# A change to a kernel

A Trainium2 kernel in raw Bass. Each change is traced through the code before it is run; then its result is given, and at the end why.

## The inputs

From the reference program:

~~~python
D_MODEL = 1024
BATCH = 1
SEQ = 256
DEPTH = 2
CHUNK = 64
N_META = 16
Q_BLOCK = 128
EPS = 1e-6
ROPE_THETA = 10000.0
RET_HEADS = 4
RET_QK_DIM = 128
RET_V_DIM = 128
RET_QK_W = RET_HEADS * RET_QK_DIM
RET_WIDTH = RET_HEADS * RET_V_DIM
MLA_HEADS = 4
MLA_NOPE = 128
MLA_ROPE = 64
MLA_V = 128
MLA_Q_RANK = 256
MLA_KV_RANK = 128
MLA_WIDTH = MLA_HEADS * MLA_V
MIX_WIDTH = RET_WIDTH + MLA_WIDTH
IN_SIZES = (RET_QK_W, RET_QK_W, RET_WIDTH, RET_WIDTH, MLA_Q_RANK, MLA_KV_RANK, MLA_ROPE)
D_IN = sum(IN_SIZES)
IN_SPLITS = tuple(int(s) for s in np.cumsum(IN_SIZES)[:-1])
D_FF = 3584
N_EXPERTS = 8
TOP_K = 2
N_DENSE = (DEPTH + 1) // 2
N_MOE = DEPTH // 2
kernel_name = "hybrid_retention_mla_moe_chunk_causal"
_drawn_inputs = setup_inputs
def setup_inputs(seed: int = 0) -> dict:
    key = jax.random.key(seed)
    ks = jax.random.split(key, 24)
    f32 = jnp.float32
    def nrm(k, shape, fan_in):
        return jax.random.normal(k, shape, f32) * (fan_in ** -0.5)
    def gain(k, shape):
        return 1.0 + 0.02 * jax.random.normal(k, shape, f32)
    return {
        "x": jax.random.normal(ks[0], (BATCH, SEQ, D_MODEL), f32),
        "meta_tokens": jax.random.normal(ks[1], (N_META, D_MODEL), f32),
        "attn_norm": gain(ks[2], (DEPTH, D_MODEL)),
        "w_in": nrm(ks[3], (DEPTH, D_MODEL, D_IN), D_MODEL),
        "q_norm": gain(ks[4], (DEPTH, MLA_Q_RANK)),
        "w_uq": nrm(ks[5], (DEPTH, MLA_Q_RANK, MLA_HEADS * (MLA_NOPE + MLA_ROPE)), MLA_Q_RANK),
        "kv_norm": gain(ks[6], (DEPTH, MLA_KV_RANK)),
        "w_ukv": nrm(ks[7], (DEPTH, MLA_KV_RANK, MLA_HEADS * (MLA_NOPE + MLA_V)), MLA_KV_RANK),
        "ret_out_gain": gain(ks[8], (DEPTH, RET_WIDTH)),
        "mla_out_gain": gain(ks[9], (DEPTH, MLA_WIDTH)),
        "w_out": nrm(ks[10], (DEPTH, MIX_WIDTH, D_MODEL), MIX_WIDTH),
        "ffn_norm": gain(ks[11], (DEPTH, D_MODEL)),
        "dense_w_gate": nrm(ks[12], (N_DENSE, D_MODEL, D_FF), D_MODEL),
        "dense_w_up": nrm(ks[13], (N_DENSE, D_MODEL, D_FF), D_MODEL),
        "dense_w_down": nrm(ks[14], (N_DENSE, D_FF, D_MODEL), D_FF),
        "router_w": nrm(ks[15], (N_MOE, D_MODEL, N_EXPERTS), D_MODEL),
        "moe_w_gate": nrm(ks[16], (N_MOE, N_EXPERTS, D_MODEL, D_FF), D_MODEL),
        "moe_w_up": nrm(ks[17], (N_MOE, N_EXPERTS, D_MODEL, D_FF), D_MODEL),
        "moe_w_down": nrm(ks[18], (N_MOE, N_EXPERTS, D_FF, D_MODEL), D_FF),
        "final_norm": gain(ks[19], (D_MODEL,)),
    }
def setup_inputs(seed=0):
    import zlib
    import numpy as np
    out = dict(_drawn_inputs(seed))
    spreads = {}
    factors = {'ret_out_gain': 4.641, 'final_norm': 8.163, 'q_norm': 3.572, 'ffn_norm': 3.396}
    for name, (base, spread) in spreads.items():
        noise = np.random.default_rng([zlib.crc32(name.encode()), seed]).standard_normal(out[name].shape)
        drawn = base * np.exp(spread * noise) if base else spread * noise
        out[name] = __import__('jax').numpy.asarray(drawn.astype(out[name].dtype))
    for name, factor in factors.items():
        out[name] = (out[name] * factor).astype(out[name].dtype)
    return out
~~~

## The kernel

This version passes the check below. Parts that the changes do not touch are left out, as marked.

~~~python
from contextlib import ExitStack
import numpy as np
import concourse.bass as bass
from concourse import mybir
F32 = mybir.dt.float32
F32R = mybir.dt.float32r
I32 = mybir.dt.int32
ALU = mybir.AluOpType
ACT = mybir.ActivationFunctionType
AX = mybir.AxisListType
P = 128
D = 1024
DK = D // P
META = 16
FRAMES = 256
# ... lines 16 to 20 left out
ROPE = 64
SCALE = (P + ROPE) ** -0.5
DFF = 3584
EXPERTS = 8
CAP = 96
TOK = 32
TILES_OF = CAP // TOK
SMALL = CAP - TOK
LIGHT = range(TILES_OF - SMALL // TOK, TILES_OF)
# ... lines 30 to 54 left out
FF_GROUPS = 4
FQ = DFF // (4 * FF_GROUPS)
FF_TILES = 4 * FQ // P
UP_UNITS, DOWN_UNITS = DK // 2, FF_TILES * D // BIG_UNIT
EXPERT_UNITS = FF_GROUPS * (UP_UNITS + DOWN_UNITS)
ROUNDS = -(-FRAMES // CAP)
PASSES = ROUNDS * EXPERTS
# ... lines 62 to 105 left out
PIECES = [(0, slice(j * 512, (j + 1) * 512), j, j == 3) for j in range(4)]
PIECES += [(1, slice(j * 1024, (j + 1) * 1024), 3, j == 1) for j in range(2)]
# ... lines 108 to 114 left out
def build(nc, stream, experts, h0, gains, router_w, fnorm, consts, out):
    with ExitStack() as ctx:
        def sb(name, shape, dt=F32):
            return ctx.enter_context(nc.sbuf_tensor(name, shape, dt))
        def sem(name):
            return ctx.enter_context(nc.semaphore(name))
# ... lines 121 to 139 left out
        trig = sb("trig", [P, 2 * D])
# ... lines 141 to 162 left out
        hn_rows = nc.dram_tensor("hn_rows", (FRAMES, D), F32).ap()
        acc_rows = nc.dram_tensor("acc_rows", (FRAMES, D), F32).ap()
# ... lines 165 to 188 left out
        rows = scratch[:, LATE_AT:LATE_AT + 2 * D].rearrange("p (t d) -> p t d", t=2)
        assert at[0] >= LATE_AT + 2 * D
        ht_flat = carve(FF_GROUPS * TILES_OF * FQ + TOK)
        ht = ht_flat[:, 0:FF_GROUPS * TILES_OF * FQ].rearrange("p (b s c) -> p b s c", b=FF_GROUPS, s=TILES_OF)
        row_quarters = ht_flat[:, TILES_OF * FQ:TILES_OF * FQ + 2 * D].rearrange("p (t d) -> p t d", t=2)
        assert at[0] >= GAIN_AT
        gain_row = carve(D)
# ... lines 196 to 203 left out
        fin = carve3(2, 4)
# ... lines 205 to 207 left out
        zeros = scratch[:, GAIN_AT:GAIN_AT + 2 * D].rearrange("p (t d) -> p t d", t=2)
        acc = trig[:, :].rearrange("p (t d) -> p t d", t=2)
        h_flat = hT[:, :, :].rearrange("p k t -> p (k t)")
        xt = h_flat[:, 0:TILES_OF * DK * TOK].rearrange("p (s c) -> p s c", s=TILES_OF)
        a_moe = h_flat[:, TILES_OF * DK * TOK:TILES_OF * (DK * TOK + FQ)].rearrange("p (s c) -> p s c", s=TILES_OF)
        G = h_flat[:, TILES_OF * (DK * TOK + FQ):TILES_OF * (DK * TOK + FQ) + 2 * CAP].rearrange("p (t s) -> p t s", t=2)
        moe_slots = [moe_pairs[i // 2][:, i % 2 * BIG_UNIT:(i % 2 + 1) * BIG_UNIT] for i in MOE_PLACES]
        back = moe_slots[0][:, 0:2 * D].rearrange("p (t d) -> p t d", t=2)
        fn_sb, graded = moe_slots[0][:, 2 * D:3 * D], moe_slots[0][:, 3 * D:3 * D + 512]
        res = moe_slots[1][:, 0:2 * D].rearrange("p (t d) -> p t d", t=2)
        into_tokens = moe_slots[1][:, 2 * D:2 * D + TILES_OF * FRAMES].rearrange("p (s n) -> p s n", s=TILES_OF)
        y_last = moe_slots[1][:, 2 * D + TILES_OF * FRAMES:2 * D + TILES_OF * (FRAMES + 256)].rearrange("p (s n) -> p s n", s=TILES_OF)
        banks = ctx.enter_context(nc.psum_tensor("bank", [P, 8, 512], F32))
        bank = [banks[:, i, :] for i in range(8)]
# ... lines 222 to 231 left out
        const_in, fn_in, out_stored = sem("const_in"), sem("fn_in"), sem("out_stored")
# ... lines 233 to 245 left out
        link_sem = sem("vector_link")
        lg_done, sel_ready, pos_done = sem("lg_done"), sem("sel_ready"), sem("pos_done")
        gexp_in, gexp_out = sem("gexp_in"), sem("gexp_out")
        tok_done, tok_free = sem("tok_done"), sem("tok_free")
        rounds_ready, order_ready = sem("rounds_ready"), sem("order_ready")
        e_gu, e_silu, e_af, total_done = sem("e_gu"), sem("e_silu"), sem("e_af"), sem("total_done")
        ht_ready, y_done, y_free = sem("ht_ready"), sem("y_done"), sem("y_free")
        ye_ready, sc_out, acc_added = sem("ye_ready"), sem("sc_out"), sem("acc_added")
        g_ready, gt_done, xg_ready = sem("g_ready"), sem("gt_done"), sem("xg_ready")
        table_set, table_out, table_link, pair_set, slot_out, table_in = (
            sem("table_set"), sem("table_out"), sem("table_link"), sem("pair_set"), sem("slot_out"), sem("table_in"))
        ranked, gates_in = sem("ranked"), sem("gates_in")
        gates_ready, hn_out, rows_in, rows_set = sem("gates_ready"), sem("hn_out"), sem("rows_in"), sem("rows_set")
        acc_out, acc_in, back_zero, back_added = sem("acc_out"), sem("acc_in"), sem("back_zero"), sem("back_added")
        norm_set = sem("norm_set")
        fsq, fstd, res_ready = sem("final_squares"), sem("final_std"), sem("res_ready")
# ... lines 262 to 267 stand in the diff
        def angles(c):
            return trig[:, c:c + L]
        def gain(c):
            return g_sb[:, c:c + 1]
        def slot(unit):
            return ring[:, slot_of(unit), :]
        def w_hi(n):
            return w_pairs[:, PAIR_AT[n % HSLOTS], :]
        def w_lo(n):
            return w_pairs[:, PAIR_AT[n % HSLOTS] + 1, :]
        def arrived(eng, unit):
            eng.wait_ge(slot_in[slot_of(unit)], 16 * (unit // SLOTS + 1 + (unit == MOVED)))
        def split(eng, unit):
            n = SPLIT_OF[unit]
            eng.wait_ge(split_lo, n + 1)
# ... lines 283 to 301 left out
        def _(sp):
# ... lines 303 to 310 left out
            for n, (u, c, i, end) in enumerate(PIECES):
                sp.dma_start(ring[:, u, c], stream[u, :, c]).then_inc(slot_in[u] if end else first_in[i], 16)
                if n < 4:
                    sp.dma_start(hT[:, 2 * n:2 * n + 2, :], h0[:, 2 * n:2 * n + 2, :]).then_inc(x_in[n], 16)
# ... lines 315 to 350 left out
            def load_two(it, e, j):
                sp.wait_ge(w_used, it * EXPERT_UNITS + (MOE_SPLIT + 2 * j + 2 - MOE_SLOTS))
# ... lines 353 to 360 left out
            def load_expert(it, e):
                for j in range(EXPERT_UNITS // 2):
                    load_two(it, e, j)
            def load_last(it, e):
                for j in range(ALONE // 2):
                    load_two(it, e, j)
                for m in range(ALONE, EXPERT_UNITS):
                    if m % 2 == 0:
                        sp.wait_ge(w_used, it * EXPERT_UNITS + (MOE_SPLIT + m - MOE_SLOTS + 2))
# ... lines 370 to 374 left out
            def ordered(n):
                return sp.value_load(order_sb[0:1, n, :], min_val=1, max_val=EXPERTS - 1)
            load_first()
            sp.wait_ge(order_ready, 1)
            with sp.Fori(1, EXPERTS - 1) as n:
                load_expert(n, ordered(n))
            sp.wait_ge(rounds_ready, 1)
            rounds = sp.value_load(rounds_sb[0:1, 0:1], min_val=1, max_val=ROUNDS)
            with sp.If(rounds > 1):
                load_expert(EXPERTS - 1, ordered(EXPERTS - 1))
                for r in range(1, ROUNDS):
                    load_expert(r * EXPERTS, 0)
                    with sp.Fori(1, EXPERTS if r < ROUNDS - 1 else EXPERTS - 1) as n:
                        load_expert(r * EXPERTS + n, ordered(n))
            with sp.Else():
# ... lines 390 to 400 stand in the diff
            nc.gpsimd.memset(eps_sb[:], EPS).then_inc(ones_set, 1)
            nc.gpsimd.memset(nmx[:], 0.0).then_inc(ones_set, 1)
            nc.gpsimd.memset(sums[:], 1.0).then_inc(ones_set, 1)
            nc.gpsimd.memset(STy[:, :, :], 0.0).then_inc(meta_zero, 1)
            pool.wait_ge(gains_in, 16)
            pool.wait_ge(rw_in, 16)
            g = g_sb[:, G_FFN + DK:G_FFN + 2 * DK].unsqueeze(2).to_broadcast([P, DK, EXPERTS])
            nc.gpsimd.tensor_tensor(rw_gain[:, :, :], rw_sb[:, :, :], g, ALU.mult).then_inc(rw_ready, 1)
            nc.gpsimd.iota(slot_sb[:, 0, :, 0:1], [[0, SLOT_COLS]], base=FRAMES, channel_multiplier=1).then_inc(table_set, 1)
            nc.gpsimd.memset(slot_sb[:, 0, :, 1:3], 0).then_inc(table_set, 1)
            for t in range(2):
                nc.gpsimd.iota(tok_pair[:, 2 * t:2 * t + 2, 0:1], [[0, 2]], base=t * P, channel_multiplier=1).then_inc(table_set, 1)
            nc.gpsimd.memset(slot_norm[:, 0:1, :], 1.0).then_inc(table_set, 1)
            pool.wait_ge(table_set, 5)
            pool.dma_start(slot_rows.rearrange("(c n) w -> c n w", c=CAP), slot_sb[0:CAP, 0, :, :]).then_inc(table_out, 16)
# ... lines 416 to 425 left out
            def pick(dst, tmp, hot, values):
                step(nc.gpsimd.tensor_tensor(tmp, hot, values, ALU.mult))
                step(nc.gpsimd.tensor_tensor(tmp[:, :, 0:4], tmp[:, :, 0:4], tmp[:, :, 4:8], ALU.add))
                step(nc.gpsimd.tensor_tensor(tmp[:, :, 0:2], tmp[:, :, 0:2], tmp[:, :, 2:4], ALU.add))
                step(nc.gpsimd.tensor_tensor(dst, tmp[:, :, 0:1], tmp[:, :, 1:2], ALU.add))
# ... lines 431 to 444 left out
            step(nc.gpsimd.tensor_tensor(place, place, at_pass[:, :].unsqueeze(1).to_broadcast([P, 2, EXPERTS]), ALU.add))
# ... lines 446 to 449 left out
            step(nc.gpsimd.tensor_tensor(slot_up, slot_f, slot_up, ALU.add))
            step(nc.gpsimd.tensor_tensor(slot_up, slot_up, slot_up2, ALU.add))
# ... lines 452 to 466 left out
            for q in range(4):
                pool.dma_start(slot_sb[TOK * q:TOK * (q + 1), :, :, :],
                               slot_rows.rearrange("(s t n) w -> t s n w", s=TILES_OF, t=TOK)).then_inc(table_in, 16)
            pool.wait_ge(table_in, 64)
            step(nc.gpsimd.tensor_copy(row_f[:, :, :].unsqueeze(3), slot_sb[:, :, :, 0:1]))
            step(nc.gpsimd.tensor_scalar(row_f[:, :, :], row_f[:, :, :], 4.0, col(C_QUARTER, 1), ALU.mult, ALU.add))
# ... lines 473 to 491 left out
            def add_rows(n):
                for s in range(TILES_OF):
                    pool.wait_ge(ye_ready, TILES_OF * n + s + 1)
                    pool.indirect_dma_start(
                        out=acc_quarters, out_offset=bass.IndirectOffsetOnAxis(ap=row_of[:, s, n:n + 1], axis=0),
                        in_=ye[:, s, :], in_offset=None, bounds_check=4 * FRAMES - 1, oob_is_err=False, compute_op=ALU.add).then_inc(acc_out, 16)
# ... lines 498 to 504 left out
            def take_back(count):
                pool.wait_ge(w_used, MOE_SPLIT + EXPERT_UNITS * (count - 1) + MOE_SLOTS + 1)
                pool.dma_start(fn_sb, fnorm[:, 0, :]).then_inc(fn_in, 16)
# ... lines 508 to 519 left out
        def _(pe):
# ... lines 521 to 529 left out
            def turn(dst, src, inc=None):
                n = src.shape[0]
                return release(nc.tensor.transpose(dst, src, ident[0:n, 0:n]), inc)
# ... lines 533 to 542 left out
            def attention(layer):
# ... lines 544 to 550 left out
                def proj(name, unit, half):
                    dst = rot_bank(name)
                    c = slice(first_of(name, layer), L)
                    early = layer == 0 and unit == 1 and half == 0
# ... lines 555 to 557 left out
                    w = [x.rearrange("p (k c) -> p k c", k=DK)[:, :, half * P:(half + 1) * P] for x in parts_of]
# ... lines 559 to 563 left out
                    if half:
                        used_up.append((w_used, 1))
                def proj_first(names):
# ... lines 567 to 571 left out
                    for k in range(DK):
# ... lines 573 to 577 left out
                        for half in range(2):
                            mm3(dst[half], [x[:, k, half * P:(half + 1) * P] for x in w], row(2 * layer, k),
# ... lines 580 to 600 left out
                def latent_scores():
# ... lines 602 to 604 left out
                    for t, (c0, n) in enumerate(parts_of):
                        for h in range(HEADS):
                            d = bank[SCORE_BANKS[h]][0:TILES[t][1], c0:c0 + n]
                            release(nc.tensor.matmul(d, tok_rows(qn[:, h, :], t), kn[:, h, 0:n], start=t == 0, stop=False,
                                                     skip_group_check=True), None)
                    for t, (c0, n) in enumerate(parts_of):
                        for h in range(HEADS):
                            d = bank[SCORE_BANKS[h]][0:TILES[t][1], c0:c0 + n]
                            x = slice(64 * (h % 2), 64 * (h % 2) + 64)
                            release(nc.tensor.matmul(d, tok_rows(qpe[x, h // 2, :], t), kpe[x, 0:n], start=False, stop=True,
                                                     skip_group_check=True), sc_done if t == len(parts_of) - 1 else None)
# ... lines 616 to 643 left out
                def weigh(name, u, vals):
# ... lines 645 to 654 left out
                    c = slice(h * P, (h + 1) * P)
# ... lines 656 to 665 left out
                def spread(name):
# ... lines 667 to 669 left out
                    q = slice(32 * h, 32 * h + 32)
# ... lines 671 to 727 left out
                def wo(d, heads, last):
                    w = [x.rearrange("p (k c) -> p k c", k=DK)[:, :, (d % 2) * P:(d % 2 + 1) * P]
                         for x in split(pe, u0 + U_WO + d // 2)]
                    for k in heads:
# ... lines 732 to 736 left out
                        inc = wo_done if last and k == 3 else mla_read if (d, k) == (DK - 1, DK - 1) else None
                        mm3(bank[(d + 4) % 8][:, p0:L], [x[:, k, :] for x in w], m, k == 4, last and k == 3, inc)
                    if last and d % 2:
# ... lines 740 to 786 left out
            def dense():
                def gate_up(c):
                    for j, kind in enumerate("gu"):
# ... lines 790 to 795 left out
                        for k0, k1 in GROUPS if first else [(0, DK)]:
                            if first:
                                pe.wait_ge(row_ready, DK + k1)
                            for f in range(2):
                                for k in range(k0, k1):
                                    last = f == 1 and k == DK - 1
                                    mm3(bank[2 * j + f][:, 0:L], [x[:, k, f * P:(f + 1) * P] for x in w],
                                        row(1, k), k == 0, k == DK - 1, (gu_done if j else g_done) if last else None)
# ... lines 804 to 832 left out
            def gather_first():
                pe.wait_ge(g_ready, 1)
                for half in range(2):
                    pe.wait_ge(gained_ready, 2 * half + 2)
                    for i in range(4):
                        for t in range(2):
                            d = 4 * half + i
                            mm(bank[7 - half][:, i * CAP:(i + 1) * CAP], rows[:, t, d * P:(d + 1) * P], G[:, t, :], t == 0, t == 1,
                               gt_done if i == 3 and t == 1 else None)
                pe.wait_ge(tok_free, 4)
            def expert(it, last=False, tiles=range(TILES_OF), first=False):
                def arrival(key):
                    m = MOE_POS[key]
                    alone = (first and m < MOE_SLOTS) or (last and m >= ALONE)
                    if m % 2 == 0:
                        pe.wait_ge(moe_in[m % MOE_SLOTS], it * (16 * EXPERT_UNITS // MOE_SLOTS) + 16 * (m // MOE_SLOTS + 1))
# ... lines 849 to 851 left out
                def both(s):
                    return s + 1 if s == tiles[0] else 1
                def up(g):
                    if first and g == 1:
                        pe.wait_ge(order_ready, 1)
                    if g == 0:
                        pe.wait_ge(xg_ready, it * TILES_OF + TILES_OF)
                    for k in range(DK):
                        if k % 2 == 0:
                            w = arrival(("w", g, k // 2)).rearrange("p (j q c) -> p j q c", j=2, q=4)
                        for s in tiles:
                            if k == 0 and TILES_OF * g + s >= 5:
                                pe.wait_ge(e_af, it * (FF_GROUPS * TILES_OF) + TILES_OF * g + s - 4)
                            for q in range(4):
# ... lines 866 to 870 left out
                                mm(bank[UP_BANKS[g][s]][TOK * q:TOK * (q + 1), 0:2 * FQ], xt[:, s, k * TOK:(k + 1) * TOK],
                                   w[:, k % 2, q, :], k == 0, k == DK - 1, inc, both(s) if inc is e_gu else 1)
                def down(g, final=False):
                    at_half = BIG_UNIT // D
                    w = {}
                    for f in range(FF_TILES):
                        end = f == FF_TILES - 1
                        for s in tiles:
                            if f == 0:
                                pe.wait_ge(ht_ready, it * (FF_GROUPS * TILES_OF) + TILES_OF * g + s + 1)
                                if g == 0 and s == tiles[0]:
                                    pe.wait_ge(y_free, it + 1)
                            for q in range(4):
                                i, c = divmod(f * D + q * 256, BIG_UNIT)
                                if c == 0 and s == tiles[0]:
                                    w[i] = arrival(("d", g, i))
                                if final and s == tiles[0] and f * D + q * 256 == BIG_UNIT + BIG_UNIT // 2:
                                    pe.wait_ge(last_in, 16)
                                inc, count = None, 1
                                if s == TILES_OF - 1 and (f, q) == (at_half, 1):
                                    inc = w_used
                                elif end and q == 3 and final:
                                    inc = y_tile
                                elif end and q == 3 and s == TILES_OF - 1:
                                    inc = w_used
                                elif end and q == 3 and g == FF_GROUPS - 1:
                                    inc, count = y_done, both(s)
                                mm(bank[DOWN_BANKS[s]][TOK * q:TOK * (q + 1), 0:256], ht[:, g, s, f * TOK:(f + 1) * TOK],
                                   w[i][:, c:c + 256], g == 0 and f == 0, g == FF_GROUPS - 1 and end, inc, count)
                for g in range(FF_GROUPS):
# ... lines 901 to 923 stand in the diff
            dense()
            attention(1)
            keep_clock(5, 3)
            routing()
            keep_clock(2, 6)
            gather_first()
            for it in range(EXPERTS - 2):
                expert(it, tiles=LIGHT if it in LIGHT_AT else range(TILES_OF), first=it == 0)
            pe.wait_ge(rounds_ready, 1)
            last = pe.value_load(rounds_sb[0:1, 1:2], min_val=EXPERTS - 1, max_val=PASSES - 1)
            with pe.Fori(EXPERTS - 2, last) as it:
                expert(it)
            expert(last, last=True, tiles=LIGHT)
        @block.scalar
        def _(act):
            A = nc.scalar.activation
            def high(n):
# ... lines 941 to 943 left out
                A(w_hi(n), slot(UNIT_OF[n]), ACT.Copy).then_inc(split_hi, 1)
            def high_piece(piece):
                u, c, i, end = piece
                act.wait_ge(slot_in[u] if end else first_in[i], 16)
                A(w_hi(u)[:, c], ring[:, u, c], ACT.Copy).then_inc(split_hi if end else first_hi, 1)
            def row_high(n, k):
# ... lines 950 to 955 left out
                A(row(n, k)[0], hT[:, k, :], ACT.Copy, scale=row_gain(n, k)).then_inc(row_hi, 1)
            def row_square(k):
                A(sq3[:, k, :], hT[:, k, :], ACT.Square).then_inc(sq_ready, 1)
            def row_root(n):
                act.wait_ge(ms_done, n + 1)
                A(std[:, 3, :], norm_bank(n)[:, 0:L], ACT.Sqrt, bias=eps_sb[:, 0:1], scale=1.0 / D).then_inc(std_ready, 1)
# ... lines 962 to 976 left out
            def attention(layer):
# ... lines 978 to 983 left out
                def keep(name, dst, rows=P, cols=L):
                    A(dst[:, first_of(name, layer):], src(name, rows, cols), ACT.Copy).then_inc(out_free, 1)
                def keep_square(name, dst, sq_dst):
                    s = src(name)
                    A(dst[:, first_of(name, layer):], s, ACT.Copy)
                    A(sq_dst[:, first_of(name, layer):], s, ACT.Square).then_inc(out_free, 1)
                def mean(name, dst, n):
                    A(dst, src(name), ACT.Copy, scale=1.0 / n).then_inc(out_free, 1)
                def root(name, dst, n):
                    A(dst[:, first_of(name, layer):], src(name), ACT.Sqrt, bias=eps_sb[:, 0:1], scale=1.0 / n).then_inc(out_free, 1)
                def keep_raw(name):
# ... lines 995 to 998 left out
                    half = ROPE // 2 if "pe" in name else P // 2
                    c = slice(first_of(name, layer), L)
                    A(raw[:, r % 3, c], s, ACT.Copy)
                    for p in range(0, P, 2 * half):
                        A(turned[p:p + half, r % 3, c], s[p + half:p + 2 * half, :], ACT.Copy)
                        x = A(turned[p + half:p + 2 * half, r % 3, c], s[p:p + half, :], ACT.Copy)
                    x.then_inc(out_free, 1)
                def exps(h):
                    act.wait_ge(p1_ready, HEADS * layer + h + 1)
                    p = p_of(h)
                    for t, (rows, c0, c1) in enumerate(PROB_TILES[0:2 if layer else 3]):
                        x = A(p[0:rows, c0:c1], p[0:rows, c0:c1], ACT.Exp, bias=nmx[0:rows, h, t:t + 1], scale=SCALE,
                              accum_out=sums[0:rows, h, t:t + 1])
                    x.then_inc(exp_done, 1)
                def tables(h):
                    act.wait_ge(pt_done, HEADS * layer + h + 1)
                    x, y = bank[4 + 2 * (h % 2)], bank[5 + 2 * (h % 2)]
                    A(STx[:, h % 2, :], x[:, 0:3 * P], ACT.Copy)
                    A(STy[0:META, h % 2, f0:L], y[0:META, f0:L], ACT.Copy).then_inc(pt_free, 1)
# ... lines 1018 to 1025 left out
                A(std[:, 2, :], std[:, 3, :], ACT.Square, scale=EPS ** 0.5).then_inc(eps_ready, 1)
# ... lines 1027 to 1061 left out
                for name in OUTS[OUTS.index("g0"):]:
                    h = int(name[-1]) if name[-1].isdigit() else 0
                    if name == "g0":
                        act.wait_ge(rv_kept, 3 * layer + 3)
                        A(rg[:, 0, f0:], src(name), ACT.Copy).then_inc(out_free, 4)
# ... lines 1067 to 1084 left out
                    elif name == "bM3":
                        for half in range(2):
                            act.wait_ge(mixf_ready, 6 * layer + half + 1)
                            x = slice(2 * half, 2 * half + 2)
                            A(mla_parts[layer][0][:, x, f0:L], qn[:, x, f0:L], ACT.Copy).then_inc(mix_hi, 1)
# ... lines 1090 to 1093 left out
                for h in range(HEADS):
                    act.wait_ge(mixf_ready, 6 * layer + 3 + h)
                    A(ret_parts[layer][0][:, h, f0:L], qT[:, h, f0:L], ACT.Copy).then_inc(mix_hi, 1)
            def dense():
                for m, (kind, c) in enumerate(FFN_ORDER):
                    n = SPLIT_OF[DENSE_AT] + m + HSLOTS
                    if kind == "u":
                        act.wait_ge(af_ready, c + 1)
                        A(ad_hi[c % 2], a_dense, ACT.Copy).then_inc(a_hi_ready, 1)
# ... lines 1103 to 1107 left out
            def turn_copies():
                def copy(n):
                    part, t = n // 2, n % 2
                    act.wait_ge(tok_done, n + 1)
                    A(acc[:, t, part * 512:(part + 1) * 512], bank[4 * part + t][:, :], ACT.Copy).then_inc(tok_free, 1)
                def square(n):
                    part, t = n // 2, n % 2
                    act.wait_ge(tok_done, n + 1)
                    A(ht_flat[:, n * 512:(n + 1) * 512], bank[4 * part + t][:, :], ACT.Square,
                      accum_out=dev_tok[:, t, part:part + 1]).then_inc(tok_square, 1)
# ... lines 1118 to 1126 left out
                A(dev_tok[:, :, 2:3], dev_tok[:, :, 2:3], ACT.Sqrt, bias=eps_sb[:, 0:1], scale=1.0 / D).then_inc(tok_std, 1)
                copy(3)
            def take_first(half):
                act.wait_ge(gt_done, half + 1)
                A(xt[:, :, half * P:(half + 1) * P].rearrange("p s (b t) -> p s b t", b=4),
                  bank[7 - half][:, 0:4 * CAP].rearrange("p (b s t) -> p s b t", b=4, s=TILES_OF), ACT.Copy).then_inc(xg_ready, 1 + half)
            def expert(it, final=False):
                A(norm_now[:, :], slot_norm[:, it, :], ACT.Copy).then_inc(norm_set, 1)
                act.wait_ge(norm_set, it + 1)
                for g in range(FF_GROUPS):
                    for s in range(TILES_OF):
                        if s < TILES_OF - 1:
                            act.wait_ge(e_gu, it * (FF_GROUPS * 2) + 2 * g + s + 1)
                        else:
                            act.wait_ge(w_used, it * EXPERT_UNITS + (MOE_SPLIT + MOE_POS["w", g, UP_UNITS - 1] + 1))
                        if g:
                            act.wait_ge(e_af, it * (FF_GROUPS * TILES_OF) + TILES_OF * (g - 1) + s + 1)
                        A(sil_moe[:, s, :], bank[UP_BANKS[g][s]][:, 0:FQ], ACT.Silu, scale=norm_now[:, s:s + 1]).then_inc(e_silu, 1)
# ... lines 1145 to 1147 left out
                act.wait_ge(acc_out, it * (16 * TILES_OF) + 16)
                for s in range(TILES_OF):
                    if s < TILES_OF - 1:
                        act.wait_ge(y_done, it * 2 + s + 1)
                    else:
                        act.wait_ge(w_used, it * EXPERT_UNITS + (MOE_SPLIT + EXPERT_UNITS))
                    A(ye[:, s, :], bank[DOWN_BANKS[s]][:, 0:256], ACT.Copy, scale=slot_gate[:, it, s:s + 1]).then_inc(ye_ready, 1)
                A(warm[:, :], eps_sb[:, :], ACT.Copy).then_inc(y_free, 1)
# ... lines 1156 to 1178 left out
            turn_copies()
            take_first(0)
            act.wait_ge(gexp_in, 1)
            A(v12[:, :, 2:3], v12[:, :, 2:3], ACT.Exp).then_inc(gexp_out, 1)
            take_first(1)
            A(warm[:, :], eps_sb[:, :], ACT.Silu).then_inc(y_free, 1)
            act.wait_ge(rounds_ready, 1)
            act.wait_ge(table_set, 5)
            act.wait_ge(rows_set, 2)
            last = act.value_load(rounds_sb[0:1, 1:2], min_val=EXPERTS - 1, max_val=PASSES - 1)
            with act.Fori(0, last) as it:
                expert(it)
            expert(last, final=True)
            A(warm[:, :], eps_sb[:, :], ACT.Sqrt)
            act.wait_ge(y_tile, 2)
# ... lines 1194 to 1202 stand in the diff
                square(2 + t)
# ... lines 1204 to 1214 stand in the diff
            chain = [0]
            def link(ins, inc=None):
                if inc is not None:
                    ins.then_inc(inc, 1)
                    dve.wait_ge(inc, 1)
                    return
                chain[0] += 1
                ins.then_inc(link_sem, 1)
                dve.wait_ge(link_sem, chain[0])
            def low(n):
                dve.wait_ge(split_hi, n + 1)
                V.tensor_tensor(w_lo(n), slot(UNIT_OF[n]), w_hi(n).bitcast(F32),
                                ALU.subtract).then_inc(split_lo, 1)
            def low_piece(piece):
                u, c, i, end = piece
# ... lines 1230 to 1237 left out
            def half_squares(n):
                dve.wait_ge(sq_ready, n * DK + 4)
                V.tensor_tensor(sq3[:, 2:4, :], sq3[:, 0:2, :], sq3[:, 2:4, :], ALU.add).then_inc(half_summed, 1)
            def sum_squares(n):
                dve.wait_ge(sq_ready, n * DK + DK)
                link(V.tensor_tensor(sq3[:, 6:8, :], sq3[:, 4:6, :], sq3[:, 6:8, :], ALU.add))
                dve.wait_ge(half_summed, n + 1)
                link(V.tensor_tensor(sq3[:, 2:4, :], sq3[:, 2:4, :], sq3[:, 6:8, :], ALU.add))
                V.tensor_tensor(sq3[:, 3, :], sq3[:, 2, :], sq3[:, 3, :], ALU.add).then_inc(sq_summed, 1)
# ... lines 1247 to 1249 left out
            def attention(layer):
# ... lines 1251 to 1253 left out
                def rope(r):
# ... lines 1255 to 1262 left out
                    c = slice(first_of(name, layer), L)
# ... lines 1264 to 1272 left out
                    if name == "kpe":
                        link(V.tensor_tensor(dst, dst, rot[:, c], ALU.add))
                        V.tensor_tensor(dst, dst, r_row[:, :], ALU.mult).then_inc(rope_done, 1)
                    else:
                        V.tensor_tensor(dst, dst, rot[:, c], ALU.add).then_inc(rope_done, 1)
# ... lines 1278 to 1283 left out
                def mask_max(h):
# ... lines 1285 to 1287 left out
                    x = V.tensor_tensor(p[:, 0:MASK], ps[:, 0:MASK], mask, ALU.add)
# ... lines 1289 to 1303 left out
                def decay(h):
# ... lines 1305 to 1308 left out
                    m = slice(32 * h, 32 * h + META)
                    V.tensor_tensor(STy[0:META, s, f0:L], bank[5][m, f0:L], t2[m, f0:L], ALU.mult).then_inc(decayed, 1)
                def rest_latent(half):
                    dve.wait_ge(mix_hi, 6 * layer + half + 1)
                    x = slice(2 * half, 2 * half + 2)
# ... lines 1314 to 1330 left out
                V.tensor_tensor(std[:, 0:2, :], std[:, 0:2, :], std[:, 2:3, :].to_broadcast([P, 2, L]), ALU.add).then_inc(mean_ready, 1)
# ... lines 1332 to 1397 left out
                for d in range(DK):
# ... lines 1399 to 1402 left out
                    V.tensor_tensor(hT[:, d, p0:L], hT[:, d, p0:L], bank[(d + 4) % 8][:, p0:L], ALU.add).then_inc(h_added, 1)
# ... lines 1404 to 1418 left out
            def gained(part):
                dve.wait_ge(gain_in, 16)
                s = slice(part * 512, (part + 1) * 512)
                for t in range(2):
                    dve.wait_ge(tok_free, 2 * part + t + 1)
                    V.tensor_tensor(rows[:, t, s], acc[:, t, s], gain_row[:, s], ALU.mult).then_inc(gained_ready, 1)
            def dense():
                def add(c, ds):
                    for d in ds:
# ... lines 1428 to 1430 left out
                        V.tensor_tensor(hT[:, d, :], hT[:, d, :], bank[4 + d % 4][:, 0:L], ALU.add).then_inc(h_added, 1)
                for m, (kind, c) in enumerate(FFN_ORDER):
# ... lines 1433 to 1437 left out
                    if kind == "u":
# ... lines 1439 to 1445 left out
                        if c:
                            add(c - 1, range(4))
                        dve.wait_ge(a_hi_ready, c + 1)
                        V.tensor_tensor(ad_lo[c % 2], a_dense, ad_hi[c % 2].bitcast(F32), ALU.subtract).then_inc(a_ready, 1)
                        if c:
                            add(c - 1, range(4, 8))
                    if m < FFN_UNITS - 2:
                        low(n)
                for d in range(DK):
                    add(CHUNKS - 1, (d,))
# ... lines 1456 to 1458 left out
            def routing():
# ... lines 1460 to 1471 left out
                link(V.tensor_tensor(ca, ca, cb, ALU.add))
                link(V.tensor_reduce(rank, ca, axis=AX.X, op=ALU.add))
                link(V.tensor_scalar(sel, rank, 2.0, None, ALU.is_lt), sel_ready)
                dve.wait_ge(tok_square, 4)
                V.tensor_tensor(dev_tok[:, :, 2:3], dev_tok[:, :, 0:1], dev_tok[:, :, 1:2], ALU.add).then_inc(tok_sum, 1)
                V.tensor_scalar(far, sel, -4096.0, 4096.0, ALU.mult, ALU.add)
# ... lines 1478 to 1480 left out
                for t in range(2):
                    x = V.tensor_tensor(route[:, 0:E, t], far[:, t, :], bank[2][:, t * E:(t + 1) * E], ALU.add)
# ... lines 1483 to 1491 left out
                link(V.tensor_scalar(v12[:, :, 3:4], v12[:, :, 2:3], 1.0, None, ALU.add))
# ... lines 1493 to 1495 left out
            def ordering():
# ... lines 1497 to 1502 left out
                link(V.scalar_tensor_tensor(out=key[:, :], in0=total, scalar=float(E), in1=number, op0=ALU.mult, op1=ALU.add))
                link(V.memset(key[:, 0:1], BIG))
                link(V.tensor_tensor(by_size, key[:, 1:E].unsqueeze(1).to_broadcast([P, E, E - 1]),
                                     key[:, :].unsqueeze(2).to_broadcast([P, E, E - 1]), ALU.is_lt))
                link(V.tensor_reduce(size_rank, by_size, axis=AX.X, op=ALU.add))
                V.tensor_scalar(light, size_rank, float(LIGHTS), float(CAP - SMALL), ALU.is_lt, ALU.mult)
                link(V.tensor_scalar(at, size_rank, 0.0, E - 1.0, ALU.is_equal, ALU.mult))
                V.tensor_tensor(v_total, light, total, ALU.add)
                link(V.tensor_tensor(at, at, size_rank, ALU.add))
                link(V.memset(at[:, 0:1], 0.0))
                V.tensor_reduce(cnt[:, 0:1], v_total, axis=AX.X, op=ALU.max)
                link(V.tensor_tensor(at_place, at.unsqueeze(1).to_broadcast([P, E, E]),
                                     number.unsqueeze(2).to_broadcast([P, E, E]), ALU.is_equal))
                V.tensor_scalar(cnt[:, 1:2], cnt[:, 0:1], float(CAP), float(PASSES - EXPERTS), ALU.is_gt, ALU.mult)
                V.tensor_scalar(cnt[:, 2:3], cnt[:, 0:1], float(CAP), float(ROUNDS - 1), ALU.is_gt, ALU.mult)
                link(V.tensor_tensor(at_place, at_place, number.unsqueeze(1).to_broadcast([P, E, E]), ALU.mult))
                V.tensor_scalar(rounds_sb[:, 1:2], cnt[:, 1:2], EXPERTS - 1.0, None, ALU.add)
                V.tensor_scalar(rounds_sb[:, 0:1], cnt[:, 2:3], 1.0, None, ALU.add).then_inc(rounds_ready, 1)
# ... lines 1521 to 1531 stand in the diff
                        dve.wait_ge(hn_out, 16)
                    for s in range(TILES_OF):
                        n = TILES_OF * g + s + 1
                        dve.wait_ge(e_silu, it * (FF_GROUPS * TILES_OF) + n)
                        V.scalar_tensor_tensor(out=a_moe[:, s, :], in0=bank[UP_BANKS[g][s]][:, FQ:2 * FQ], scalar=slot_norm[:, it, s:s + 1],
                                               in1=sil_moe[:, s, :], op0=ALU.mult, op1=ALU.mult).then_inc(e_af, 1)
                        dve.wait_ge(e_af, it * (FF_GROUPS * TILES_OF) + n)
                        V.transpose(ht[:, g, s, :], a_moe[:, s, :]).then_inc(ht_ready, 1)
                if final:
                    for s in range(TILES_OF):
                        for t in range(2):
                            x = V.tensor_scalar(into_tokens[:, s, t * P:(t + 1) * P], col(C_IOTA), slot_tok[:, it, t, s:s + 1],
                                                slot_gate[:, it, s:s + 1], ALU.is_equal, ALU.mult)
                    x.then_inc(tokens_set, 1)
                    dve.wait_ge(acc_in, 16)
                    V.tensor_tensor(acc, acc, back, ALU.add).then_inc(back_added, 1)
                    return
                dve.wait_ge(w_used, it * EXPERT_UNITS + (MOE_SPLIT + MOE_POS["w", FF_GROUPS - 1, UP_UNITS - 1] + 1))
                dve.wait_ge(gates_ready, 3)
                dve.wait_ge(rows_in, it * (16 * TILES_OF) + 16 * TILES_OF)
# ... lines 1552 to 1568 left out
            low(SPLIT_OF[ATTN1_AT] + 1)
            half_squares(2)
            sum_squares(2)
            low(SPLIT_OF[ATTN1_AT] + 2)
            attention(1)
            routing()
            dve.wait_ge(rounds_ready, 1)
            dve.wait_ge(table_set, 5)
            last = dve.value_load(rounds_sb[0:1, 1:2], min_val=EXPERTS - 1, max_val=PASSES - 1)
            with dve.Fori(0, last) as it:
                expert(it)
            expert(last, final=True)
            def eps_of(t):
                dve.wait_ge(fsq, t + 1)
                V.tensor_scalar(fin[:, t, 2:3], fin[:, t, 0:1], EPS, None, ALU.add).then_inc(fin_eps, 1)
# ... lines 1584 to 1605 stand in the diff
    pos = np.arange(L, dtype=f)
    def angles(dim):
        inv = f(10000.0) ** (-np.arange(0, dim, 2, dtype=f) / f(dim))
        ang = (pos[:, None] * inv[None, :]).astype(f)
        return np.cos(ang).astype(f).T, np.sin(ang).astype(f).T
    table = np.zeros((P, T_COLS + C_COLS), f)
    trig, c = table[:, :T_COLS], table[:, T_COLS:]
    cos, sin = angles(P)
    trig[:, T_COS:T_COS + L], trig[:, T_SIN:T_SIN + L] = np.tile(cos, (2, 1)), np.concatenate([-sin, sin])
    cos, sin = angles(ROPE)
    trig[:, T_COS64:T_COS64 + L], trig[:, T_SIN64:T_SIN64 + L] = np.tile(cos, (4, 1)), np.tile(np.concatenate([-sin, sin]), (2, 1))
    c[:, C_ID:C_ID + P] = np.eye(P)
    c[:, C_TRI:C_TRI + P] = np.triu(np.ones((P, P)), 1)
    c[:, C_IOTA:C_IOTA + P] = np.arange(P)
    c[:, C_QUARTER] = np.arange(P) // TOK
# ... lines 1621 to 1639 left out
def kernel(**inputs):
# ... lines 1641 to 1668 left out
    def ffn(at, gate, up, down):
        for n, (kind, c) in enumerate(FFN_ORDER):
            if kind == "d":
                units[at + n] = down[256 * c:256 * (c + 1)].reshape(2, P, D).transpose(1, 0, 2).reshape(P, UNIT)
# ... lines 1673 to 1675 left out
    for e in range(EXPERTS):
        gate, up = [x[n][0, e].reshape(DK, P, FF_GROUPS, 4, FQ) for n in ("moe_w_gate", "moe_w_up")]
        down = x["moe_w_down"][0, e].reshape(FF_GROUPS, 4, FF_TILES, TOK, D).transpose(0, 1, 3, 2, 4)
        down = down.reshape(FF_GROUPS, P, DOWN_UNITS, BIG_UNIT)
# ... lines 1680 to 1688 left out
    h0 = _np.concatenate([x["meta_tokens"], x["x"][0]], axis=0).T.reshape(DK, P, L).transpose(1, 0, 2)
    arrays = {
        "stream": units, "experts": big_units.reshape(-1, P, 2 * BIG_UNIT), "h0": h0, "gains": gains,
        "router_w": x["router_w"][0].reshape(DK, P, EXPERTS).transpose(1, 0, 2),
        "fnorm": _np.broadcast_to(_np.stack([x["final_norm"], x["ffn_norm"][1]]), (P, 2, D)), "consts": consts,
# ... lines 1694 to 1697 left out
    args.append(nc.dram_tensor("out", (FRAMES, D), _mybir.dt.float32, kind="ExternalOutput").ap())
    build(nc, *args)
    r = _run(nc, [arrays], core_ids=[0])
    return _np.asarray(r.results[0]["out"]).reshape(1, FRAMES, D)
~~~

## The check

Each version is built for the chip and then run in the instruction-level simulator with its race detector on. The run must end, and the outputs must be finite and agree with the reference within bounds. A version can fail by a data race, a semaphore race, a deadlock, NaN or inf, wrong values, a read of memory that it has not written, or a refusal by the build. The simulator fills memory that was never written with NaN and refuses most reads of bytes that still belong to an earlier tile.

## Change 1, to the kernel above

~~~diff
--- before.py
+++ after.py
@@ -262,6 +262,8 @@
         fin_eps, fin_scale = sem("fin_eps"), sem("fin_scale")
         graded_ready, last_half = sem("graded_ready"), sem("last_half")
         y_tile, y_copied, y_moved, tokens_set = sem("y_tile"), sem("y_copied"), sem("y_moved"), sem("tokens_set")
+        def summed(t, h0, h1):
+            return banks[:, 2 * h0:2 * h1, t * 256:(t + 1) * 256]
         def col(c, n=P):
             return c_sb[:, c:c + n]
         ident, tri = col(C_ID), col(C_TRI)
@@ -390,11 +392,12 @@
                 sp.nop()
             last = sp.value_load(rounds_sb[0:1, 1:2], min_val=EXPERTS - 1, max_val=PASSES - 1)
             load_last(last, ordered(EXPERTS - 1))
-            sp.wait_ge(res_ready, 1)
-            sp.dma_start(out[0:P, :], res[:, 0, :]).then_inc(out_stored, 16)
-            sp.wait_ge(res_ready, 2)
-            sp.dma_start(out[P:2 * P, 0:512], res[:, 1, 0:512]).then_inc(out_stored, 16)
-            sp.wait_ge(out_stored, 48)
+            for t in range(2):
+                sp.wait_ge(res_ready, t + 1)
+                sp.dma_start(out[t * P:(t + 1) * P, 512:D], res[:, t, 512:D]).then_inc(out_stored, 16)
+                sp.wait_ge(last_half, t + 1)
+                sp.dma_start(out[t * P:(t + 1) * P, 0:512], res[:, t, 0:512]).then_inc(out_stored, 16)
+            sp.wait_ge(out_stored, 64)
         @block.gpsimd
         def _(pool):
             nc.gpsimd.memset(ones, 1.0).then_inc(ones_set, 1)
@@ -901,23 +904,33 @@
                     up(g)
                 for g in range(FF_GROUPS - 1):
                     down(g)
+                if last:
+                    pe.wait_ge(ht_ready, it * (FF_GROUPS * TILES_OF) + FF_GROUPS * TILES_OF)
+                    rest_of_tokens()
                 down(FF_GROUPS - 1, final=last)
                 if last:
-                    for s in tiles:
-                        scatter_last(s)
+                    for half in range(2):
+                        for s in tiles:
+                            scatter_last(half, s)
                 assert not used_up
-            def scatter_last(s):
-                pe.wait_ge(tokens_set, 1)
-                pe.wait_ge(y_moved if s == LIGHT[0] else y_copied, 1)
-                for half in range(2):
+            def rest_of_tokens():
+                for q in range(4):
                     for t in range(2):
-                        for q in (2 * half, 2 * half + 1):
-                            r = slice(TOK * q, TOK * (q + 1))
-                            i = nc.tensor.matmul(bank[q][:, t * 256:(t + 1) * 256], into_tokens[r, s, t * P:(t + 1) * P],
-                                                 y_last[r, s, :], start=s == LIGHT[0] and t == 0, stop=s == TILES_OF - 1,
-                                                 skip_group_check=True)
-                    if s == TILES_OF - 1:
-                        i.then_inc(sc_out, 1)
+                        if q == 0 and t == 0:
+                            pe.wait_ge(back_added, 1)
+                        nc.tensor.matmul(bank[q][:, t * 256:(t + 1) * 256], ident, acc[:, t, q * 256:(q + 1) * 256],
+                                         start=t == 0, stop=False, skip_group_check=True)
+            def scatter_last(half, s):
+                if half == 0:
+                    pe.wait_ge(tokens_set, 1)
+                    pe.wait_ge(y_moved if s == LIGHT[0] else y_copied, 1)
+                for t in range(2):
+                    for q in (2 * half, 2 * half + 1):
+                        r = slice(TOK * q, TOK * (q + 1))
+                        i = nc.tensor.matmul(bank[q][:, t * 256:(t + 1) * 256], into_tokens[r, s, t * P:(t + 1) * P],
+                                             y_last[r, s, :], start=False, stop=s == TILES_OF - 1, skip_group_check=True)
+                if s == TILES_OF - 1:
+                    i.then_inc(sc_out, 1)
             pe.wait_ge(ones_set, 4)
             keep_clock(16)
             attention(0)
@@ -1194,9 +1207,8 @@
             A(y_last[:, LIGHT[1], :], bank[DOWN_BANKS[LIGHT[1]]][:, 0:256], ACT.Copy).then_inc(y_copied, 1)
             def square(n):
                 t, half = n % 2, n // 2
-                c = slice(half * 512, (half + 1) * 512)
-                act.wait_ge(acc_added, n + 1)
-                A(ht_flat[:, n * 512:(n + 1) * 512], acc[:, t, c], ACT.Square, scale=D ** -0.5, accum_out=fin[:, t, half:half + 1]).then_inc(fsq, 1)
+                act.wait_ge(sc_out, half + 1)
+                A(ht_flat[:, n * 512:(n + 1) * 512].rearrange("p (q c) -> p q c", q=2), summed(t, half, half + 1), ACT.Square, scale=D ** -0.5, accum_out=fin[:, t, half:half + 1]).then_inc(fsq, 1)
             square(0)
             square(1)
             for t in range(2):
@@ -1204,11 +1216,10 @@
                 act.wait_ge(fsq, t + 3)
                 act.wait_ge(fin_eps, t + 1)
                 A(fin[:, t, 3:4], fin[:, t, 1:2], ACT.Sqrt, bias=fin[:, t, 2:3]).then_inc(fstd, 1)
-            act.wait_ge(graded_ready, 1)
-            act.wait_ge(fin_scale, 2)
-            A(res[:, 1, 512:D], graded, ACT.Copy, scale=fin[:, 1, 3:4]).then_inc(last_half, 1)
-            act.wait_ge(last_half, 1)
-            act.dma_start(out[P:2 * P, 512:D], res[:, 1, 512:D]).then_inc(out_stored, 16)
+            for t in range(2):
+                act.wait_ge(graded_ready, t + 1)
+                act.wait_ge(fin_scale, t + 1)
+                A(res[:, t, 0:512], acc[:, t, 0:512], ACT.Copy, scale=fin[:, t, 3:4]).then_inc(last_half, 1)
         @block.vector
         def _(dve):
             V = nc.vector
@@ -1521,11 +1532,6 @@
                 link(V.tensor_reduce(v_total, at_place, axis=AX.X, op=ALU.add))
                 V.scalar_tensor_tensor(out=at, in0=light, scalar=float(SLOT_COLS), in1=at, op0=ALU.mult, op1=ALU.add)
                 link(V.tensor_copy(order_sb[:, :, 0], v_total), order_ready)
-            def add_out(j):
-                t, half = j % 2, j // 2
-                dve.wait_ge(sc_out, half + 1)
-                a = acc[:, t, half * 512:(half + 1) * 512].rearrange("p (q c) -> p q c", q=2)
-                V.tensor_tensor(a, a, banks[:, 2 * half:2 * half + 2, t * 256:(t + 1) * 256], ALU.add).then_inc(acc_added, 1)
             def expert(it, final=False):
                 for g in range(FF_GROUPS):
                     if g == 1:
@@ -1584,22 +1590,18 @@
             dve.wait_ge(y_tile, 1)
             V.tensor_copy(y_last[:, LIGHT[0], :], bank[DOWN_BANKS[LIGHT[0]]][:, 0:256]).then_inc(y_moved, 1)
             dve.wait_ge(fn_in, 16)
-            dve.wait_ge(back_added, 1)
-            add_out(0)
-            add_out(1)
             eps_of(0)
-            add_out(2)
             eps_of(1)
-            add_out(3)
             for t in range(2):
-                if t:
-                    dve.wait_ge(acc_added, 4)
-                    V.tensor_tensor(graded, acc[:, 1, 512:D], fn_sb[:, 512:D], ALU.mult).then_inc(graded_ready, 1)
+                V.tensor_tensor(acc[:, t, 0:512].rearrange("p (q c) -> p q c", q=2), summed(t, 0, 1),
+                                fn_sb[:, 0:512].rearrange("p (q c) -> p q c", q=2), ALU.mult).then_inc(graded_ready, 1)
+            for t in range(2):
                 dve.wait_ge(fstd, t + 1)
                 V.reciprocal(fin[:, t, 3:4], fin[:, t, 3:4]).then_inc(fin_scale, 1)
                 dve.wait_ge(fin_scale, t + 1)
-                c = slice(0, 512 if t else D)
-                V.scalar_tensor_tensor(out=res[:, t, c], in0=acc[:, t, c], scalar=fin[:, t, 3:4], in1=fn_sb[:, c],
+                dve.wait_ge(fsq, 4)
+                V.scalar_tensor_tensor(out=res[:, t, 512:D].rearrange("p (q c) -> p q c", q=2), in0=summed(t, 1, 2),
+                                       scalar=fin[:, t, 3:4], in1=fn_sb[:, 512:D].rearrange("p (q c) -> p q c", q=2),
                                        op0=ALU.mult, op1=ALU.mult).then_inc(res_ready, 1)
 def _tables():
     f = np.float32
~~~

### Trace

1. Hunks in order.
 - `summed(t, h0, h1)`: a view of banks `2*h0` to `2*h1`, columns `t*256` to `t*256+256`.
 - SP tail: four stores in place of two; waits on `res_ready`, `last_half`; `out_stored` goes from 48 to 64.
 - PE: before `down(3)` of the last expert, a wait on `ht_ready` and `rest_of_tokens()`, eight identity matmuls of `acc` into banks 0-3. `scatter_last(half, s)` now loops half outside s, with `start=False`.
 - ACT `square`: waits on `sc_out`, reads PSUM. The ACT tail copies `acc[:, t, 0:512]` into `res` and no longer stores.
 - DVE: `add_out` and `acc_added` go; `graded_ready` is raised twice; the `res` product covers columns 512 to 1023 only, from PSUM.

2. SP counts. Each t gives two stores of 16, so 4 × 16 = 64, matching `sp.wait_ge(out_stored, 64)`. The removed ACT store was the third of the old 48. The first store of t covers columns 512:D after `res_ready` t+1, raised by the DVE product; the second covers 0:512 after `last_half` t+1, raised by the ACT copy. All four quarters of `out` are written once. Closed.

3. PE wait before the identity matmuls. Banks 0-3 may hold gate and up results of the last expert. `pe.wait_ge(ht_ready, it * 12 + 12)` demands all twelve transposes. Each transpose follows `e_af`, raised by the DVE product reading the up bank, which itself follows `e_silu`, raised after ACT read it. The loops on ACT and DVE run over all three s even with LIGHT tiles, so 12 is reached. At that count no reader of an up bank remains. Closed for up banks.

4. Do banks 0-3 include a bank in which `down` is accumulating? A start there would clear bits of a group begun in `down(0)`. DOWN_BANKS is left out. The up matmuls wait `3*g + s - 4` on `e_af` once the index reaches 5, which implies five up banks. The next expert's up runs before the `y_free` wait placed in `down`, while ACT may still read down banks, so the two sets are disjoint: five and three make eight. LIGHT is range(1, 3). The old scatter wrote banks 0-3 for s=1 with `y_moved` but not `y_copied` waited on, while ACT might still be reading DOWN_BANKS[2]; so that bank lies outside 0-3 in the passing kernel. For DOWN_BANKS[1] the old order proves less, since `y_moved` means it has been read. That is not settled by a printed line. DOWN_BANKS[0] is idle in the last expert, and `y_free` is waited in `down(0)`. The split five and three fits down in 5-7, and nothing printed puts bank DOWN_BANKS[1] inside 0-3.

5. Can the new `back_added` wait close a cycle? PE waits for DVE's `V.tensor_tensor(acc, acc, back, ALU.add)`, which waits `acc_in`. The pool's visible gate is `w_used` at `MOE_SPLIT + EXPERT_UNITS*(count-1) + MOE_SLOTS + 1`. From the slices, BIG_UNIT holds 2 × 4 × 448 = 3584, FF_TILES is 7, DOWN_UNITS 2, EXPERT_UNITS 24. Before `down(3)` the last expert has raised 16 for up and 6 for three downs: 22. A slot is 3584 × 4 = 14336 bytes, so at most 16 fit in the 224 KiB of a partition, and MOE_SLOTS + 1 is at most 17. DVE reaches the add without `y_tile`, which comes later in its stream. `last_in` and the SP loads need `w_used` up to 24 − MOE_SLOTS, already given. The rest of `take_back` is left out; from what is printed there is no cycle.

6. Accumulation bits. For each q, `start=t == 0` clears bank q and writes columns 0-255; t=1 has start False, finds clear bits in 256-511 and overwrites. Scatter then has `start=False` on set bits over all 128 partitions and adds. The Trainium skill's PSUM page states exactly this add/overwrite rule and that `first_mm` clears the whole bank, so one start per bank is right. The sum is acc + back + scatter, as before.

7. Row tiles. Scatter with `r = slice(32q, 32q+32)` writes bank q only, so adjacent row tiles go to different banks. The full-array identity writes to the same banks are separated by all of `down(3)` and by the `y_moved` round trip, which cannot be met before them. Closed.

8. Scatter waits. Half 0, s=1 waits `tokens_set` and `y_moved`; s=2 waits `y_copied` and raises `sc_out` to 1 on the last matmul of banks 0 and 1. Half 1 needs no waits as PE has passed them, and raises 2. Matmuls complete in program order, per the TensorE page, so each increment covers its half.

9. ACT against PE. `square(0)` and `square(1)` wait `sc_out` 1 and read banks 0-1 while PE may write 2-3: different banks. `square(2)` waits 2 and reads 2-3. The output `ht_flat` was read by `down(3)`, earlier on PE than `sc_out`. Input and output views are both [128, 2, 256]. Closed.

10. ACT against DVE on PSUM. Is the first product reading banks 0-1 while ACT squares them? DVE runs `eps_of(1)` first, waiting `fsq` 2, so both squares of half 0 are complete. ACT is then on banks 2-3. The product on banks 2-3 follows `dve.wait_ge(fsq, 4)`, and the later ACT work reads SBUF only. No shared bank remains.

11. Writes to `acc`. DVE overwrites `acc[:, t, 0:512]` with no direct wait on `back_added`. The chain is `back_added` → PE identity reads → `sc_out` → ACT → `fsq` 2 → DVE. It orders both the PE reads and the earlier DVE write. ACT reads after `graded_ready` t+1.

12. Scale chain. ACT t=0: square(2), `fsq` 3, `fin_eps` 1, Sqrt, `fstd` 1; t=1: square(3), `fsq` 4, `fin_eps` 2, `fstd` 2. DVE raised both `fin_eps` earlier, so its `fsq` 4 wait at t=0 cannot block ACT. Reciprocal raises `fin_scale`, waited by DVE itself and by ACT. Columns 0:512 get acc × fn × scale, the others sum × scale × fn: equal to the old value.

13. Operand rules. Each DVE instruction has one PSUM tensor input, with `fn_sb` in SBUF and waited by `fn_in` 16. Identity and `acc` are both F32 SBUF, output 256 fp32 columns in one bank. Reads spanning two banks occurred in the old `add_out`.

14. Weighing: the riskiest access is the early start on banks 0-3; `ht_ready` at 12 closes it for up banks, and the bank split leaves only a small unseen doubt about DOWN_BANKS[1] and the tail of `take_back`. Every other access traced above is ordered by a printed wait. The forecast is a pass.

Verdict before the run: it passes the check (chance of passing: 85 in 100).

### Result

The version passed the check. It also gave the right result on a Trainium2 chip.

## Why change 1 passed

A near version failed with a data race:

~~~text
PsumBankConflict: PSUM bank conflict (core 0): DVE READ(bank) and the earlier Activation READ(bank) both use PSUM bank 2, partitions 0-31, and nothing orders them: the earlier instruction is Activation instruction #550 and engine DVE is only synchronized with Activation instructions through #549.
Prior Instruction I-12357 : ACT Activation wait:S[sc_out]>=2 out=[dt.float32@scratch_set+13984:[[16672, 128], [1, 512]], dt.float32@scratch_set+16601:[[16672, 128], [1, 1]]] in=[dt.float32@bank_set+1280:[[4096, 128], [512, 2], [1, 256]], 0, 0.03125, 0] func=ActivationFunctionType.Square  update:S[final_squares]++1
[cut]
~~~

From that version to this one (the hunks that bear on the fault; 2 others are left out):

~~~diff
--- before.py
+++ after.py
@@ -1594,14 +1594,13 @@
             eps_of(1)
             for t in range(2):
-                if t:
-                    dve.wait_ge(sc_out, 2)
-                    V.tensor_tensor(graded.rearrange("p (q c) -> p q c", q=2), summed(1, 1, 2),
-                                    fn_sb[:, 512:D].rearrange("p (q c) -> p q c", q=2), ALU.mult).then_inc(graded_ready, 1)
+                V.tensor_tensor(acc[:, t, 0:512].rearrange("p (q c) -> p q c", q=2), summed(t, 0, 1),
+                                fn_sb[:, 0:512].rearrange("p (q c) -> p q c", q=2), ALU.mult).then_inc(graded_ready, 1)
+            for t in range(2):
                 dve.wait_ge(fstd, t + 1)
                 V.reciprocal(fin[:, t, 3:4], fin[:, t, 3:4]).then_inc(fin_scale, 1)
                 dve.wait_ge(fin_scale, t + 1)
-                h1 = 1 if t else 2
-                V.scalar_tensor_tensor(out=res[:, t, 0:512 * h1].rearrange("p (q c) -> p q c", c=256), in0=summed(t, 0, h1),
-                                       scalar=fin[:, t, 3:4], in1=fn_sb[:, 0:512 * h1].rearrange("p (q c) -> p q c", c=256),
+                dve.wait_ge(fsq, 4)
+                V.scalar_tensor_tensor(out=res[:, t, 512:D].rearrange("p (q c) -> p q c", q=2), in0=summed(t, 1, 2),
+                                       scalar=fin[:, t, 3:4], in1=fn_sb[:, 512:D].rearrange("p (q c) -> p q c", q=2),
                                        op0=ALU.mult, op1=ALU.mult).then_inc(res_ready, 1)
 def _tables():
~~~

The easiest break is two engines in one PSUM bank at the tail, since DVE now multiplies straight from the banks ACT squares. `eps_of(1)` waits for `fsq` 2, so both squares over banks 0 and 1 are finished before `summed(t, 0, 1)` is read. ACT is then on banks 2 and 3. The products over `summed(t, 1, 2)` stand behind `dve.wait_ge(fsq, 4)`, so both squares there are finished too.

The near version lacks that wait. Its t=0 product reads `summed(0, 0, 2)`, banks 0 to 3, after only `fstd` 1. The message's ACT instruction #550 reads `bank_set+1280`, which is 2 × 512 + 256: bank 2, t=1, so `square(3)`. #549, the last one DVE knows, is then the t=0 Sqrt that raises `fstd`. The DVE instruction is cut from the message. It is likely the t=0 product; the `graded` product behind `sc_out` 2 would be exposed the same way.

The deciding rule is in the message and in the Trainium skill's PSUM page: two engines on one bank and quadrant collide, reads against reads included.

The early identity matmuls are held by `ht_ready` at 12 and `back_added`, with one start per bank.

The trace in hindsight. The trace reached the outcome for the right cause. Step 10 decided it: `fsq` 2 covers banks 0 and 1, `fsq` 4 covers banks 2 and 3, the very order the near version lacked. Recounted: four stores of 16 make 64; 16 + 6 = 22 `w_used` before `down(3)`, against at most 17. Step 4's placing of DOWN_BANKS[1] outside banks 0-3 and step 5's account of the rest of `take_back` rest on left-out lines. The pass in the simulator and the right result on the chip answer both doubts for this version's run; the bank numbers themselves stay unprinted.

To carry over. When SBUF reads are moved to PSUM shared with another engine's reads, check for each bank that the wait before the read covers the last read by the other engine, not merely the last write.
